# A change to a kernel

A Trainium2 kernel in Tile. Each change is traced through the code before it is run; then its result is given, and at the end why.

## The inputs

From the reference program:

~~~python
D_MODEL = 1024
BATCH = 1
SEQ = 2048
DEPTH = 1
CHUNK = 64
Q_BLOCK = 128
NORM_EPS = 1e-6
MASK_VALUE = -1e30
TINY = 1e-30
MIX_WIDTH = D_MODEL
HGRN_HEADS = 4
HGRN_WIDTH = MIX_WIDTH // 4
HGRN_KEY_DIM = HGRN_WIDTH // HGRN_HEADS
HGRN_VAL_DIM = HGRN_WIDTH // HGRN_HEADS
POOL_WINDOWS = (2, 4, 8, 16)
POOL_GROUPS = len(POOL_WINDOWS)
POOL_WIDTH = MIX_WIDTH // 4
POOL_GROUP_DIM = POOL_WIDTH // POOL_GROUPS
FOX_HEADS = 8
FOX_WIDTH = MIX_WIDTH // 2
FOX_HEAD_DIM = FOX_WIDTH // FOX_HEADS
IN_WIDTHS = (HGRN_WIDTH, HGRN_WIDTH, HGRN_WIDTH, HGRN_WIDTH,
             POOL_WIDTH, POOL_WIDTH,
             FOX_WIDTH, FOX_WIDTH, FOX_WIDTH, FOX_WIDTH, FOX_HEADS)
IN_WIDTH = int(sum(IN_WIDTHS))
IN_SPLIT_POINTS = tuple(int(v) for v in np.cumsum(IN_WIDTHS)[:-1])
kernel_name = "hybrid_hgrn2_pool_fox_stream_encoder"
_drawn_inputs = setup_inputs
def setup_inputs(seed: int = 0) -> dict:
    key = jax.random.key(seed)
    ks = jax.random.split(key, 11)
    f32 = jnp.float32
    x = jax.random.normal(ks[0], (BATCH, SEQ, D_MODEL), f32)
    lower_bounds = jax.random.normal(ks[1], (DEPTH, HGRN_WIDTH), f32)
    pre_norm_g = 1.0 + 0.05 * jax.random.normal(ks[2], (DEPTH, D_MODEL), f32)
    w_in = jax.random.normal(ks[3], (DEPTH, D_MODEL, IN_WIDTH), f32) * D_MODEL ** -0.5
    hgrn_norm_g = 1.0 + 0.05 * jax.random.normal(ks[4], (DEPTH, HGRN_WIDTH), f32)
    fox_f_bias = jax.random.uniform(ks[5], (DEPTH, FOX_HEADS), f32, minval=1.0, maxval=4.0)
    pool_w = jax.random.normal(ks[6], (DEPTH, POOL_GROUPS, POOL_GROUP_DIM, POOL_GROUP_DIM), f32) * POOL_GROUP_DIM ** -0.5
    pool_scale = jax.random.uniform(ks[7], (DEPTH, POOL_WIDTH), f32, minval=0.5, maxval=1.5)
    w_out = jax.random.normal(ks[8], (DEPTH, MIX_WIDTH, D_MODEL), f32) * MIX_WIDTH ** -0.5
    post_norm_g = 1.0 + 0.05 * jax.random.normal(ks[9], (DEPTH, D_MODEL), f32)
    return {"x": x, "lower_bounds": lower_bounds, "pre_norm_g": pre_norm_g, "w_in": w_in,
            "hgrn_norm_g": hgrn_norm_g, "fox_f_bias": fox_f_bias, "pool_w": pool_w,
            "pool_scale": pool_scale, "w_out": w_out, "post_norm_g": post_norm_g}
def setup_inputs(seed=0):
    import zlib
    import numpy as np
    out = dict(_drawn_inputs(seed))
    spreads = {}
    factors = {}
    for name, (base, spread) in spreads.items():
        noise = np.random.default_rng([zlib.crc32(name.encode()), seed]).standard_normal(out[name].shape)
        drawn = base * np.exp(spread * noise) if base else spread * noise
        out[name] = __import__('jax').numpy.asarray(drawn.astype(out[name].dtype))
    for name, factor in factors.items():
        out[name] = (out[name] * factor).astype(out[name].dtype)
    return out
~~~

## The kernel

This version passes the check below. Parts that the changes do not touch are left out, as marked.

~~~python
import math
from contextlib import ExitStack
import concourse.bass as bass
import concourse.tile as tile
from concourse import mybir
from concourse.bass import ds, ts
from concourse.masks import make_identity
from concourse._compat import with_exitstack
F16 = mybir.dt.float16
BF16 = mybir.dt.bfloat16
F32 = mybir.dt.float32
I32 = mybir.dt.int32
I8 = mybir.dt.int8
AF = mybir.ActivationFunctionType
ALU = mybir.AluOpType
AX = mybir.AxisListType
PSUM = bass.MemoryType.PSUM
T = 2048
D = 1024
P = 128
NT = T // P
KC = D // P
GT = 512
NG = T // GT
EPS = 1e-6
TINY = 1e-30
SW = 256.0
SH = 16.0
INV = 1.0 / (SW * SH)
SM = 16.0
SV = 16.0
LEVELS = (64, 32, 16, 8, 4, 2)
WK = 2
NQ = 4
LEAD = 6
MTL = 3
BANKS = dict(mx=3, st=2, o=1, ty=2)
TAIL = (("ty", "ty"), ("st", "st"), ("mx", "mx"), ("mx", "o", "ty"))
GATE = 8
LAG = 4
GCPRE = 8
RATE = 0.45
POOL_LV = (64, 32, 16, 8, 4, 2)
LOGP = math.log(256.0)
NEG = -1e30
QA, FA, IA, GA, UB, GB, QC, KCOL, VC, GC, FC = (
    0, 256, 512, 768, 1024, 1280, 1536, 2048, 2560, 3072, 3584)
@with_exitstack
def kernel_body(
    ctx: ExitStack,
    tc: tile.TileContext,
    x, lower_bounds, pre_norm_g, w_in, hgrn_norm_g, fox_f_bias,
    pool_w, pool_scale, w_out, post_norm_g,
    out,
):
    nc = tc.nc
    V, S, G, PE = nc.vector, nc.scalar, nc.gpsimd, nc.tensor
# ... lines 58 to 61 left out
    cp = ctx.enter_context(tc.tile_pool(name="cp", bufs=1))
    spool = ctx.enter_context(tc.tile_pool(name="spool", bufs=3))
    S.preload_act_table_set("natural_log_exp_and_others")
    idf = cp.tile([P, P], F32, tag="idf", name="idf")
    make_identity(nc, idf)
    cneg = cp.tile([P, 8], F32, tag="cneg", name="cneg")
    G.memset(cneg, -0.5)
    g256 = cp.tile([P, KC], F32, tag="g256", name="g256")
    nc.scalar.dma_start(g256, pre_norm_g.rearrange("o (k p) -> p (o k)", p=P), allow_slow_non_contiguous=True)
    V.tensor_scalar(g256, g256, SW, None, op0=ALU.mult)
    fcs = cp.tile([P, NT, 8], F32, tag="fcs", name="fcs")
    chi = cp.tile([P, P], F16, tag="chi", name="chi")
    clo = cp.tile([P, P], F16, tag="clo", name="clo")
    biasg = cp.tile([P, NG, P], F32, tag="biasg", name="biasg")
    cref8 = cp.tile([P, NG, 8], F32, tag="cref8", name="cref8")
    qh_d = tc.dram_tile([4, P, T], F16, name="qh_d")
    ql_d = tc.dram_tile([4, P, T], F16, name="ql_d")
    kh_d = tc.dram_tile([4, P, T], F16, name="kh_d")
    kl_d = tc.dram_tile([4, P, T], F16, name="kl_d")
    na_d = tc.dram_tile([T, 256], F32, name="na_d")
    gc_d = tc.dram_tile([T, 512], F32, name="gc_d")
    c_d = tc.dram_tile([4, 8, T], F16, name="c_d")
    mh_d = tc.dram_tile([T, 6 * P], F16, name="mh_d")
    ml_d = tc.dram_tile([T, 6 * P], F16, name="ml_d")
    bh_d = tc.dram_tile([NT, P, 2, P], F16, name="bh_d")
    bl_d = tc.dram_tile([NT, P, 2, P], F16, name="bl_d")
    state = {"step": 0}
    phA = ExitStack()
    hpool = ctx.enter_context(tc.tile_pool(name="hpool", bufs=1, reuse_waits="tile"))
    wpool = phA.enter_context(tc.tile_pool(name="wpool", bufs=3, reuse_waits="tile"))
    phP = ExitStack()
    psA = phP.enter_context(tc.tile_pool(name="psA", bufs=1, space=PSUM, reuse_waits="tile"))
    def big(i, name):
        return hpool.tile([P, KC, T // 2], F16, tag=f"big{i}", name=name)
    hTs = [(big(2 * i, f"hTh{i}"), big(2 * i + 1, f"hTl{i}")) for i in range(2)]
    def h_at(t0, n):
        i, o = divmod(t0, T // 2)
        return hTs[i][0][:, :, o:o + n], hTs[i][1][:, :, o:o + n]
    def pj(name):
        return psA.tile([P, 512], F32, tag="pj", name=name, bufs=2)
    def pm(name):
        return psA.tile([P, 512], F32, tag="pm", name=name, bufs=6)
    ordered = [True]
    def sp(ins):
        if ordered[0]:
            tc.keep_in_program_order(ins)
        return ins
    def w_parts(segs, name, pool=None, hi_eng=None, stage=None, extra=0):
        n = sum(w for _, w in segs)
        pool = pool or wpool
        wh = pool.tile([P, KC, n + extra], F16, tag="wh", name=f"wh_{name}")
        wl = pool.tile([P, KC, n + extra], F16, tag="wl", name=f"wl_{name}")
        staged = {}
        def load(q):
            if stage:
                st = stage(f"wst_{name}_{q}").rearrange("p (k n) -> p k n", k=WK)
            else:
                st = wpool.tile([P, WK, n], F32, tag="wst", name=f"wst_{name}_{q}", bufs=3)
            o = 0
            for c0, w in segs:
                sp(nc.sync.dma_start(st[:, :, o:o + w],
                                     win[q * WK * P:(q + 1) * WK * P, c0:c0 + w].rearrange("(k p) c -> p k c", p=P)))
                o += w
            staged[q] = st
        def halves(q):
            st = staged.pop(q)
            for kk in range(WK):
                k = q * WK + kk
                if hi_eng is None:
                    sp(S.activation(wh[:, k, :n], st[:, kk, :], AF.Copy, bias=0.0, scale=g256[:, k:k + 1]))
                else:
                    sp(hi_eng.tensor_scalar(wh[:, k, :n], st[:, kk, :], g256[:, k:k + 1], 1.0, op0=ALU.mult, op1=ALU.mult))
                sp(V.scalar_tensor_tensor(wl[:, k, :n], st[:, kk, :], g256[:, k:k + 1], wh[:, k, :n],
                                          op0=ALU.mult, op1=ALU.subtract))
        return (wh, wl), load, halves
    def load_w(segs, name, pool=None):
        w, load, halves = w_parts(segs, name, pool)
        for q in range(KC // WK):
            load(q)
            halves(q)
        return w
    def proj_cm(ps, w, c0, g):
        wh, wl = w
        hh, hl = h_at(g * GT, GT)
        i = 0
        for a, b in ((wh, hh), (wl, hh), (wh, hl)):
            for k in range(KC):
                PE.matmul(ps, a[:, k, c0:c0 + P], b[:, k, :], start=i == 0, stop=i == 3 * KC - 1)
                i += 1
    def proj_tm(ps, w, c0, n, t):
        wh, wl = w
        hh, hl = h_at(t * P, P)
        order = [(k, a, b) for k in range(KC) for a, b in ((hh, wh), (hh, wl), (hl, wh))]
        if t < 4:
            order.sort(key=lambda o: o[1] is hl)
        for i, (k, a, b) in enumerate(order):
            PE.matmul(ps, a[:, k, :], b[:, k, c0:c0 + n], start=i == 0, stop=i == 3 * KC - 1)
    last_pow = [None]
    xts = {}
    def x_dma(xpool, t, tag="xt"):
        xt = (xpool if tag == "xt" else ap).tile([P, D], F32, tag=tag, name=f"xt{t}", bufs=2)
        sp(nc.sync.dma_start(xt, xf[t * P:(t + 1) * P, :]))
        xts[t] = xt
    def x_parts(xpool, t, tag="xt"):
# ... lines 166 to 168 left out
        ss = xpool.tile([P, 4], F32, tag="ss", name=f"ss{t}", bufs=2)
        xh = xpool.tile([P, D], F16, tag="xh", name=f"xh{t}", bufs=2)
        xl = xpool.tile([P, D], F16, tag="xl", name=f"xl{t}", bufs=2)
        hh, hl = h_at(t * P, P)
        sp(S.activation(xh.bitcast(BF16), xt, AF.Square, bias=0.0, scale=1.0, accum_out=ss[:, 0:1]))
# ... lines 174 to 177 left out
        sp(S.activation(xh, xt, AF.Copy, bias=0.0, scale=ss[:, 2:3]))
# ... lines 179 to 183 left out
    def x_load(xpool, t, tag="xt"):
        for _ in x_parts(xpool, t, tag):
            pass
    xs = ExitStack()
    ap = xs.enter_context(tc.tile_pool(name="apool", bufs=2, side="right", reuse_waits="tile"))
    def tok_i(t, wi, va):
        tt = t % 4
        pi = pj(f"pi{t}")
        proj_tm(pi[:, :264], wi, 0, 264, t)
        sp(S.activation(va[:, tt, :], pi[:, :256], AF.Copy, bias=0.0, scale=INV))
        sp(S.activation(fcs[:, t, :], pi[:, 256:264], AF.Copy, bias=0.0, scale=INV))
    def t512(tag, nm, bufs=2):
        return ap.tile([P, GT], F32, tag=tag, name=nm, bufs=bufs)
    def tmp(nm):
        return t512("tmp", nm, 4)
    def hgrn_f(g, ct, wf, bank=None):
# ... lines 200 to 204 left out
        S.activation(E, pf, AF.Abs, bias=0.0, scale=INV)
        S.activation(z, pf, AF.Copy, bias=0.0, scale=INV)
        S.activation(E, E, AF.Exp, bias=0.0, scale=-1.0)
        S.activation(E, E, AF.Ln, bias=1.0, scale=1.0)
        sg = tmp(f"sg{u}")
        V.scalar_tensor_tensor(sg, z, 0.0, E, op0=ALU.min, op1=ALU.subtract)
        E1 = V if g == 0 else G
        E1.tensor_tensor(z, sg, z, op=ALU.subtract)
        S.activation(z, z, AF.Exp, bias=0.0, scale=1.0)
# ... lines 214 to 216 left out
        S.activation(E, E, AF.Exp, bias=0.0, scale=-1.0)
        S.activation(E, E, AF.Ln, bias=lbt[:, 4 + ct:5 + ct], scale=lbt[:, 2 + ct:3 + ct])
        V.tensor_tensor(E, E, sg, op=ALU.add)
        V.tensor_scalar(E, E, lbt[:, 6 + ct:7 + ct], None, op0=ALU.max)
        b = t512("b", f"b{u}")
        V.tensor_tensor_scan(b, d0, E, initial=0.0, op0=ALU.mult, op1=ALU.add)
# ... lines 223 to 227 left out
        S.activation(k_d, lfo, AF.Exp, bias=0.0, scale=-1.0)
        S.activation(q_d, lfo, AF.Exp, bias=0.0, scale=1.0)
# ... lines 230 to 233 left out
        S.activation(kk, kk, AF.Exp, bias=0.0, scale=1.0)
        G.tensor_tensor(kk, kk, k, op=ALU.mult)
        e = t512("qhat", f"qhat{u}")
        S.activation(e, b, AF.Exp, bias=0.0, scale=1.0)
        el = ap.tile([P, 4], F32, tag="el", name=f"el{u}", bufs=2)
# ... lines 239 to 247 left out
        S.activation(th, pq, AF.Exp, bias=0.0, scale=-INV)
        V.tensor_scalar(th, th, 1e37, 1.0, op0=ALU.min, op1=ALU.add)
        V.reciprocal(th, th)
        qs = t512("qs", f"qs{u}")
        V.tensor_tensor(qs, th, pq, op=ALU.mult)
# ... lines 253 to 255 left out
    def run(steps):
        for _ in steps:
            pass
    def hgrn_unit(g, ct, va):
# ... lines 260 to 262 left out
        at = ap.tile([P, 2, 4, P], F32, tag="at", name=f"at{u}", bufs=2)
# ... lines 264 to 275 left out
        S.activation(khT, pk, AF.Copy, bias=0.0, scale=1.0)
        yield "B"
        for li, h in enumerate(LEVELS):
            X = t512("X", f"X{u}_{h}", 4)
            Z = Zs[zc[0] % NZ]
# ... lines 281 to 283 left out
            n = GT // (2 * h)
            mid = bv[:, :, 0, h - 1:h].to_broadcast([P, n, h])
            E1 = G if h in POOL_LV else V
            E1.tensor_tensor(Xv[:, :, 1, :], bv[:, :, 1, :], mid, op=ALU.subtract)
            E1.tensor_tensor(Xv[:, :, 0, :], mid, bv[:, :, 0, :], op=ALU.subtract)
            S.activation(X, X, AF.Exp, bias=0.0, scale=1.0)
            qv = qs.rearrange("p (t n two h) -> p t n two h", t=4, two=2, h=h)
# ... lines 291 to 293 left out
            for hh in range(2):
                r = slice(64 * hh, 64 * hh + 64)
                V.tensor_tensor(Z[r, :, hh, :].rearrange("p t (n h) -> p t n h", h=h), X5[r, :, :, 1, :], qv[r, :, :, 1, :], op=ALU.mult)
            pl = pm(f"pl{u}_{h}")
            plv = pl.rearrange("p (t u c) -> p t u c", t=4, u=2)
            for tt in range(4):
                PE.matmul(plv[:, tt].rearrange("p u c -> p (u c)"), X[:, tt * P:(tt + 1) * P], Z[:, tt].rearrange("p u c -> p (u c)"),
                          start=tt == 0, stop=tt == 3, skip_group_check=True)
            nb = 64 // h
            for hh in range(2):
                dst = at[:, hh].rearrange("p t (n two h) -> p t n two h", two=2, h=h)[:, :, :, 1, :]
                V.copy_predicated(dst, masks[h].rearrange("p (n h) -> p n h", h=h).unsqueeze(1).to_broadcast([P, 4, nb, h]),
                                  plv[:, :, hh].rearrange("p t (n h) -> p t n h", h=h))
            if li == 1:
                pu = pm(f"pu{u}")
                for tt in range(4):
                    PE.matmul(pu[:, tt * P:(tt + 1) * P], khT[:, tt * P:(tt + 1) * P], va[:, tt, ct * P:(ct + 1) * P],
                              start=tt == 0, stop=tt == 3, skip_group_check=True)
                olds = []
                for tt in range(4):
                    old = Sst[ct][Scur[ct] % NS]
                    Scur[ct] += 1
                    new = Sst[ct][Scur[ct] % NS]
                    olds.append(old)
                    for hh in range(2):
                        r = slice(64 * hh, 64 * hh + 64)
                        V.scalar_tensor_tensor(new[r, r], old[r, r], f["el"][r, tt:tt + 1],
                                               pu[r, tt * P + 64 * hh:tt * P + 64 * hh + 64], op0=ALU.mult, op1=ALU.add)
            if li == 3:
                po = pm(f"po{u}")
                for tt in range(4):
                    PE.matmul(po[:, tt * P:(tt + 1) * P], f["qh"][:, tt * P:(tt + 1) * P], olds[tt], start=tt == 0, stop=False,
                              skip_group_check=True)
            if li % 2 == 1:
                yield "L"
        for tt in range(4):
            for hh in range(2):
                c = 64 * hh
                PE.matmul(po[:, tt * P + c:tt * P + c + 64], at[:, hh, tt, :], va[:, tt, ct * P + c:ct * P + c + 64],
                          start=False, stop=(tt == 3 and hh == 1), skip_group_check=True)
        sq = tmp(f"sq{u}")
        S.activation(sq, po, AF.Square, bias=0.0, scale=1.0)
        rs = ap.tile([P, 16], F32, tag="rs", name=f"rs{u}", bufs=2)
        V.tensor_reduce(rs[:, 0:8], sq.rearrange("p (u v) -> p u v", v=64), op=ALU.add, axis=AX.X)
        V.tensor_scalar(rs[:, 0:8], rs[:, 0:8], 1.0 / 64, EPS / (INV * INV), op0=ALU.mult, op1=ALU.add)
        G.tensor_tensor(rs[:, 8:16], rs[:, 0:8], cneg, op=ALU.pow)
        ma = t512("ma", f"ma{u}", 1)
        V.tensor_tensor(ma.rearrange("p (u v) -> p u v", v=64), po.rearrange("p (u v) -> p u v", v=64),
                        rs[:, 8:16].unsqueeze(2).to_broadcast([P, 8, 64]), op=ALU.mult)
        nc.sync.dma_start(na_d[g * GT:(g + 1) * GT, ct * P:(ct + 1) * P].rearrange("(t p) c -> p t c", p=P),
                          ma.rearrange("p (t c) -> p t c", t=4))
        yield "D"
    def split(pool, src, scale, nm, n=GT):
        hi = pool.tile([P, GT], F16, tag="sph", name=f"{nm}h")[:, :n]
        lo = pool.tile([P, GT], F16, tag="spl", name=f"{nm}l")[:, :n]
        S.activation(hi, src, AF.Copy, bias=0.0, scale=scale)
        if scale == 1.0:
            V.tensor_tensor(lo, src, hi, op=ALU.subtract)
        else:
            V.scalar_tensor_tensor(lo, src, scale, hi, op0=ALU.mult, op1=ALU.subtract)
        return hi, lo
    def store_cm(src, ct, g):
        for v, dst in zip(split(spool, src, 1.0, f"mb{ct}_{g}_"), (bh_d, bl_d)):
            nc.sync.dma_start(dst[4 * g:4 * g + 4, :, ct, :].rearrange("t p c -> p t c"),
                              v.rearrange("p (t c) -> p t c", t=4))
    def store_tm(src, slot, g):
        for v, dst in zip(split(spool, src, 1.0, f"mx{slot}_{g}_"), (mh_d, ml_d)):
            nc.sync.dma_start(dst[g * GT:(g + 1) * GT, slot * P:(slot + 1) * P].rearrange("(t p) c -> p t c", p=P),
                              v.rearrange("p (t c) -> p t c", t=4))
    def kq_chunk(nm, half, c, g, w, hd, ld):
        ps = pj(f"p{nm}{half}{c}{g}")
        proj_cm(ps, w, c * P, g)
        hi, lo = split(spool, ps, INV, f"{nm}{half}{c}{g}")
        ct = 2 * half + c
        nc.sync.dma_start(hd[ct, :, g * GT:(g + 1) * GT], hi)
        nc.sync.dma_start(ld[ct, :, g * GT:(g + 1) * GT], lo)
    def kq_blocks():
        todo = [("k", KCOL, 1, kh_d, kl_d), ("q", QC, 0, qh_d, ql_d), ("q", QC, 1, qh_d, ql_d)]
        ws = [load_w([(todo[0][1] + 256, 256)], "k1")]
        yield
        for n, (nm, base, half, hd, ld) in enumerate(todo):
            if n + 1 < len(todo):
                nx = todo[n + 1]
                ws.append(load_w([(nx[1] + 256 * nx[2], 256)], f"{nx[0]}{nx[2]}"))
            else:
                ws.append(load_w([(GA, 256)], "ga"))
            for c in range(2):
                for g in range(NG):
                    kq_chunk(nm, half, c, g, ws[n], hd, ld)
                    yield
        state["wga"] = ws[-1]
    xstk = ExitStack()
    gwp = xstk.enter_context(tc.tile_pool(name="gwp", bufs=1, side="right", reuse_waits="tile"))
    xpool = xstk.enter_context(tc.tile_pool(name="xpool", bufs=2, side="right", reuse_waits="tile"))
    units = [(g, ct) for g in range(NG) for ct in range(2)]
    def new_tokens(g):
        return ap.tile([P, 4, 256], F32, tag="va", name=f"va{g}", bufs=2)
    toks = {0: new_tokens(0)}
    x_dma(xpool, 0)
    wi, load, halves = w_parts([(IA, 256)], "i", hi_eng=G, stage=tmp, extra=8)
# ... lines 394 to 406 left out
    halves(1)
    sp(V.tensor_tensor(wfc, wfc, g256.unsqueeze(2).to_broadcast([P, KC, 8]), op=ALU.mult))
    sp(V.tensor_copy(wi[0][:, :, 256:264], wfc))
    sp(V.tensor_tensor(wi[1][:, :, 256:264], wfc, wi[0][:, :, 256:264], op=ALU.subtract))
    next(x1)
    halves(2)
# ... lines 413 to 437 left out
    lbt = ap.tile([P, 8], F32, tag="lbt", name="lbt", bufs=1)
    nc.sync.dma_start(lbt[:, 0:2], lower_bounds.rearrange("o (c p) -> p (o c)", p=P), allow_slow_non_contiguous=True)
    lb_e = ap.tile([P, 2], F32, tag="lb_e", name="lb_e", bufs=1)
    V.tensor_tensor(lb_e, lbt[:, 0:2], lbt[:, 0:2], op=ALU.subtract)
    S.activation(lb_e, lb_e, AF.Exp, bias=0.0, scale=1.0)
    lb_r = ap.tile([P, 2], F32, tag="lb_r", name="lb_r", bufs=1)
    V.reciprocal(lb_r, lb_e)
    V.tensor_tensor(lb_e, lb_e, lb_r, op=ALU.mult)
# ... lines 446 to 449 left out
    S.activation(lb_e, lb_e, AF.Ln, bias=0.0, scale=1.0)
    S.activation(lb_r, lb_r, AF.Ln, bias=0.0, scale=2.0 ** 50)
# ... lines 452 to 457 left out
    d0 = ap.tile([P, GT], F32, tag="d0", name="d0", bufs=1)
    G.memset(d0, 1.0)
    G.memset(d0.rearrange("p (n t) -> p n t", t=P)[:, :, 0:1], 0.0)
    odd = ap.tile([P, 2], F32, tag="odd", name="odd", bufs=1)
# ... lines 462 to 464 left out
    for h in LEVELS:
        m = ap.tile([P, 64], I8, tag=f"m{h}", name=f"m{h}", bufs=1)
        nb = 64 // h
        G.memset(m, 1)
        G.affine_select(out=m, in_=m, pattern=[[-2 * h, nb], [0, h]], compare_op=ALU.is_ge,
                        fill=0, base=0, channel_multiplier=1)
        G.affine_select(out=m, in_=m, pattern=[[2 * h, nb], [0, h]], compare_op=ALU.is_ge,
                        fill=0, base=h - 1, channel_multiplier=-1)
        masks[h] = m
    mdiag = ap.tile([P, P], F32, tag="mdiag", name="mdiag", bufs=1)
    G.memset(mdiag, 1.0)
    G.affine_select(out=mdiag, in_=mdiag, pattern=[[-2, 64], [0, 2]], compare_op=ALU.is_ge,
                    fill=0.0, base=0, channel_multiplier=1)
    G.affine_select(out=mdiag, in_=mdiag, pattern=[[1, P]], compare_op=ALU.is_ge,
                    fill=0.0, base=0, channel_multiplier=-1)
    idh = cp.tile([P, P], F16, tag="idh", name="idh")
    V.tensor_copy(idh, idf)
    idb = cp.tile([P, P], BF16, tag="idb", name="idb")
    V.tensor_copy(idb, idf)
    negq = cp.tile([P, P], BF16, tag="negq", name="negq")
    G.memset(negq, 0.0)
    G.affine_select(out=negq, in_=negq, pattern=[[-1, P]], compare_op=ALU.is_ge,
                    fill=NEG, base=0, channel_multiplier=1)
    negk = cp.tile([P, P], BF16, tag="negk", name="negk")
    G.memset(negk, 0.0)
    G.affine_select(out=negk, in_=negk, pattern=[[1, P]], compare_op=ALU.is_ge,
                    fill=NEG, base=0, channel_multiplier=-1)
    NS = 5
    Sst, Scur = [], [0, 0]
    for ct in range(2):
        Sst.append([])
        for i in range(NS):
            s0 = ap.tile([P, P], F32, tag=f"S{ct}_{i}", name=f"S{ct}_{i}", bufs=1)
            V.memset(s0, 0.0)
            Sst[ct].append(s0)
    NZ = 3
    Zs = []
    for i in range(NZ):
        z = ap.tile([P, 4, 2, 64], F32, tag=f"Z{i}", name=f"Z{i}", bufs=1)
# ... lines 504 to 589 left out
    vp = ctx.enter_context(tc.tile_pool(name="vp", bufs=1, side="right", reuse_waits="tile"))
    Vt = vp.tile([P, NT, 8, 130], F16, tag="Vt", name="Vt")
    G.memset(Vt[:, :, :, 64:65], SV)
    K2, KA = [None] * NG, [None] * NG
    for c in range(2):
        K2[c] = vp.tile([P, 8, GT], F16, tag=f"K2_{c}", name=f"K2_{c}")
        KA[c] = vp.tile([P, 8, GT], F16, tag=f"KA_{c}", name=f"KA_{c}")
    QMs, QQs, QBs = [], [], []
    for i in range(NQ):
        qm = vp.tile([P, GT], F16, tag=f"QM{i}", name=f"QM{i}")
        G.memset(qm[64:68], 256.0)
        G.memset(qm[64:66], 0.0)
        qb = vp.tile([P, GT], F16, tag=f"QB{i}", name=f"QB{i}")
# ... lines 603 to 605 left out
        QQs.append(vp.tile([P, GT], F16, tag=f"QQ{i}", name=f"QQ{i}"))
    bs = ExitStack()
    fp = bs.enter_context(tc.tile_pool(name="fpool", bufs=1, side="right", reuse_waits="tile"))
    def fgates():
        fb = fp.tile([P, 8], F32, tag="fb", name="fb")
        nc.sync.dma_start(fb, fox_f_bias[0:1, :].to_broadcast([P, 8]))
        iot = fp.tile([P, P], I32, tag="iot", name="iot")
        G.iota(iot, pattern=[[1, P]], base=P, channel_multiplier=-1)
        V.tensor_scalar(iot, iot, 7, None, op0=ALU.bitwise_and)
        dlt = fp.tile([P, P], F32, tag="dlt", name="dlt")
        V.tensor_scalar(dlt, iot, 0, None, op0=ALU.is_equal)
        A0 = fp.tile([P, P], F32, tag="A0", name="A0")
        G.affine_select(out=A0, in_=dlt, pattern=[[1, P]], compare_op=ALU.is_ge, fill=0.0, base=-8, channel_multiplier=-1)
        V.tensor_tensor(fcs, fcs, fb.unsqueeze(1).to_broadcast([P, NT, 8]), op=ALU.add)
        fz = fcs.rearrange("p n h -> p (n h)")
        ea = fp.tile([P, P], F32, tag="ea", name="ea")
        S.activation(ea, fz, AF.Abs, bias=0.0, scale=1.0)
        S.activation(ea, ea, AF.Exp, bias=0.0, scale=-1.0)
        S.activation(ea, ea, AF.Ln, bias=1.0, scale=1.0)
        V.scalar_tensor_tensor(ea, fz, 0.0, ea, op0=ALU.min, op1=ALU.subtract)
        c256 = fp.tile([P, P], F16, tag="c256", name="c256")
        G.memset(c256, 256.0)
        Bs, Ls = [], []
        for g in range(NG):
            Bg = fp.tile([P, P], F32, tag=f"B{g}", name=f"B{g}")
            G.affine_select(out=Bg, in_=dlt, pattern=[[0, P]], compare_op=ALU.is_ge, fill=0.0,
                            base=32 * g - 1, channel_multiplier=-1)
            Lg = fp.tile([P, P], F32, tag=f"L{g}", name=f"L{g}")
            V.tensor_tensor(Lg, A0, Bg, op=ALU.subtract)
            Bs.append(Bg)
            Ls.append(Lg)
        ones = fp.tile([P, P], F32, tag="ones", name="ones")
        G.memset(ones, 1.0)
# ... lines 639 to 641 left out
        lfT = fp.tile([P, P], F32, tag="lfT", name="lfT")
        V.tensor_copy(lfT, p1[:, :P])
        cw = fp.tile([P, P], F32, tag="cw", name="cw")
        V.tensor_tensor_scan(cw, ones, lfT, initial=0.0, op0=ALU.mult, op1=ALU.add)
        totb = fp.tile([P, P], F32, tag="totb", name="totb")
        V.tensor_scalar(totb, ones, cw[:, P - 1:P], None, op0=ALU.mult)
# ... lines 648 to 650 left out
        for g in range(NG):
            PE.matmul(pdl[:, g:g + 1], Ls[g], totb[:, 0:1], start=g == 0, stop=g == NG - 1, skip_group_check=True)
            PE.matmul(pcr[:, 8 * g:8 * g + 8], totb, Bs[g][:, 0:8], start=g == 0, stop=g == NG - 1, skip_group_check=True)
        dl = fp.tile([P, NG], F32, tag="dl", name="dl")
        V.tensor_copy(dl, pdl[:, :NG])
        V.tensor_scalar(cref8.rearrange("p g h -> p (g h)"), pcr[:, :32], 8.0, None, op0=ALU.mult)
        crs = []
        for g in range(NG):
            cr = fp.tile([P, P], F32, tag=f"crel{g}", name=f"crel{g}")
            V.tensor_scalar(cr, cw, dl[:, g:g + 1], None, op0=ALU.add)
            crs.append(cr)
        c32 = fp.tile([P, P], F32, tag="c32", name="c32")
        V.tensor_scalar(c32, crs[0], -1.0 / 32, None, op0=ALU.mult)
        V.tensor_copy(chi, c32)
        V.tensor_tensor(clo, c32, chi, op=ALU.subtract)
        for i, src in enumerate((c256, c256, chi, clo)):
            nc.sync.dma_start(c_d[i].rearrange("h (t c) -> t h c", c=P), src)
        yield
        pb = pm("pbias")
        for g in range(NG):
            PE.transpose(pb[:, g * P:(g + 1) * P], crs[g], idf)
        V.tensor_scalar(biasg.rearrange("p g c -> p (g c)"), pb, -1.0, LOGP, op0=ALU.mult, op1=ALU.add)
        yield
    fg = fgates()
    i = 0
    for _ in kq:
# ... lines 677 to 679 left out
    for _ in fg:
        pass
    bs.close()
    bp = bs.enter_context(tc.tile_pool(name="bpool", bufs=2, side="right", reuse_waits="tile"))
    pscl = bp.tile([P, 2], F32, tag="pscl", name="pscl", bufs=1)
    nc.sync.dma_start(pscl, pool_scale.rearrange("o (c p) -> p (o c)", p=P), allow_slow_non_contiguous=True)
    V.tensor_scalar(pscl, pscl, SM * INV * 0.5, None, op0=ALU.mult)
    def kload(c):
        tok = ds(c * GT, GT)
        nc.sync.dma_start(KA[c][64:68], c_d[:, :, tok])
        nc.sync.dma_start(KA[c][0:64], kh_d[:, :, tok].rearrange("c (e p) t -> p (c e) t", p=64))
        nc.sync.dma_start(K2[c][0:64], kh_d[:, :, tok].rearrange("c (e p) t -> p (c e) t", p=64))
        nc.sync.dma_start(K2[c][64:128], kl_d[:, :, tok].rearrange("c (e p) t -> p (c e) t", p=64))
    def v_block(half):
        w = load_w([(VC + 256 * half, 256)], f"v{half}") if half else wv0
        for t in range(NT):
            ps = pj(f"pv{half}_{t}")
            proj_tm(ps[:, :256], w, 0, 256, t)
            pv = ps[:, :256].rearrange("p (h d) -> p h d", d=64)
            vh = Vt[:, t, 4 * half:4 * half + 4, 0:64]
            S.activation(vh, pv, AF.Copy, bias=0.0, scale=INV * SV)
            V.scalar_tensor_tensor(Vt[:, t, 4 * half:4 * half + 4, 65:129], pv, INV * SV, vh, op0=ALU.mult, op1=ALU.subtract)
            yield
    def pool_block(wu, wgb):
        later = None
        for ct in range(2):
            pw = bp.tile([P, P], F32, tag="pw", name=f"pw{ct}", bufs=2)
            V.memset(pw, 0.0)
            for q in range(2):
                nc.sync.dma_start(pw[64 * q:64 * q + 64, 64 * q:64 * q + 64], pool_w[0, 2 * ct + q])
            wins = (2, 4) if ct == 0 else (8, 16)
            cor = bp.tile([P, 16], F32, tag="cor", name=f"cor{ct}", bufs=2)
            G.iota(cor, pattern=[[1, 16]], base=1, channel_multiplier=0, allow_small_or_imprecise_dtypes=True)
            invw = bp.tile([P, 1], F32, tag="invw", name=f"invw{ct}", bufs=2)
            for q in range(2):
                r = slice(64 * q, 64 * q + 64)
                V.tensor_scalar(cor[r], cor[r], float(wins[q]), 1.0 / wins[q], op0=ALU.min, op1=ALU.mult)
                V.memset(invw[r], 1.0 / wins[q])
            V.reciprocal(cor, cor)
            carry = None
            for g in range(NG):
                pu = pj(f"pu{ct}{g}")
                proj_cm(pu, wu, ct * P, g)
                ut = bp.tile([P, 16 + GT], F32, tag="ut", name=f"ut{ct}{g}", bufs=2)
                if g == 0:
                    V.memset(ut[:, 0:16], 0.0)
                else:
                    V.tensor_copy(ut[:, 0:16], carry[:, GT:GT + 16])
                S.activation(ut[:, 16:], pu, AF.Copy, bias=0.0, scale=INV)
                carry = ut
                cur, n = ut, 16 + GT
                accs = {}
                wd = 1
                while wd < wins[1]:
                    nx = bp.tile([P, 16 + GT], F32, tag=f"acc{wd.bit_length() % 2}", name=f"acc{ct}{g}_{wd}", bufs=1)
                    s0 = 2 * wd - 1
                    G.tensor_tensor(nx[:, s0:], cur[:, s0:], cur[:, s0 - wd:n - wd], op=ALU.add)
                    wd *= 2
                    accs[wd] = nx
                    cur = nx
                po = bp.tile([P, GT], F32, tag="po", name=f"po{ct}{g}", bufs=2)
                for q in range(2):
                    r = slice(64 * q, 64 * q + 64)
                    src = accs[wins[q]]
                    if g == 0:
                        V.tensor_tensor(src[r, 16:32], src[r, 16:32], cor[r], op=ALU.mult)
                    V.scalar_tensor_tensor(po[r], src[r, 16:], invw[r], ut[r, 16:], op0=ALU.mult, op1=ALU.subtract)
                pg = pj(f"pgb{ct}{g}")
                proj_cm(pg, wgb, ct * P, g)
                gt = bp.tile([P, GT], F32, tag="gtb", name=f"gtb{ct}{g}", bufs=2)
                S.activation(gt, pg, AF.Tanh, bias=0.0, scale=INV * 0.5)
                V.scalar_tensor_tensor(gt, gt, 1.0, pg, op0=ALU.add, op1=ALU.mult)
                if later:
                    later()
                def later(ct=ct, g=g, po=po, gt=gt, pw=pw):
                    pp = pm(f"pp{ct}{g}")
                    PE.matmul(pp, pw, po, start=True, stop=True)
                    mb = bp.tile([P, GT], F32, tag="mb", name=f"mb{ct}{g}", bufs=1)
                    V.scalar_tensor_tensor(mb, pp, pscl[:, ct:ct + 1], gt, op0=ALU.mult, op1=ALU.mult)
                    store_cm(mb, ct, g)
                yield
        yield
        later()
    wv0 = load_w([(VC, 256)], "v0")
    gnb = bp.tile([P, 256], F32, tag="gnb", name="gnb", bufs=1)
    nc.sync.dma_start(gnb, hgrn_norm_g[0:1, :].to_broadcast([P, 256]))
    V.tensor_scalar(gnb, gnb, SM * INV * 0.5, None, op0=ALU.mult)
    for t in range(NT):
        rows = slice(t * P, (t + 1) * P)
        na = bp.tile([P, 256], F32, tag="na", name=f"na{t}", bufs=2)
        nc.sync.dma_start(na, na_d[rows, :])
        pg = pj(f"pga{t}")
        proj_tm(pg[:, :256], state["wga"], 0, 256, t)
        ga = bp.tile([P, 256], F32, tag="ga", name=f"ga{t}", bufs=1)
        S.activation(ga, pg[:, :256], AF.Tanh, bias=0.0, scale=INV * 0.5)
        V.scalar_tensor_tensor(ga, ga, 1.0, pg[:, :256], op0=ALU.add, op1=ALU.mult)
        G.tensor_tensor(na, na, gnb, op=ALU.mult)
        V.tensor_tensor(na, na, ga, op=ALU.mult)
        for v, dst in zip(split(spool, na, 1.0, f"mxa{t}_", 256), (mh_d, ml_d)):
            nc.sync.dma_start(dst[rows, 0:256], v[:, 0:256])
    for half in range(2):
        for _ in v_block(half):
            pass
    kload(0)
    kload(1)
    wu = load_w([(UB, 256)], "u")
    wgb = load_w([(GB, 256)], "gb")
    for _ in pool_block(wu, wgb):
        pass
    wgc = [load_w([(GC + 256 * half, 256)], f"gc{half}") for half in range(2)]
    bs.close()
    phP.close()
    wk = ctx.enter_context(tc.tile_pool(name="wk", bufs=2, side="right", reuse_waits="tile"))
    psB = ctx.enter_context(tc.tile_pool(name="psB", bufs=1, space=PSUM, reuse_waits="tile"))
    def bank(tag, name):
        return psB.tile([P, 512], F32, tag=tag, name=name, bufs=BANKS[tag])
    def gc_steps():
        for t in range(NT):
            for half in range(2):
                ps = bank("ty", f"pgc{half}_{t}")
                proj_tm(ps[:, :256], wgc[half], 0, 256, t)
                gt = wk.tile([P, 256], F32, tag="gtc", name=f"gtc{half}_{t}", bufs=2)
                S.activation(gt, ps[:, :256], AF.Tanh, bias=0.0, scale=INV * 0.5)
                V.scalar_tensor_tensor(gt, gt, 1.0, ps[:, :256], op0=ALU.add, op1=ALU.mult)
                nc.sync.dma_start(gc_d[t * P:(t + 1) * P, 256 * half:256 * half + 256], gt)
                yield
    lz = {}
    def wo_steps():
        woh, wol = big(0, "woh"), big(1, "wol")
        lz["woh"], lz["wol"] = woh, wol
        for k in range(KC):
            kr = (0, 1, 4, 5, 6, 7, 2, 3)[k]
            for q in range(2):
                cs = slice(512 * q, 512 * q + 512)
                st = wpool.tile([P, 512], F32, tag="wst", name=f"wo{k}_{q}", bufs=3)
                nc.sync.dma_start(st, wout[kr * P:(kr + 1) * P, cs])
                S.activation(woh[:, k, cs], st, AF.Copy, bias=0.0, scale=SW)
                V.scalar_tensor_tensor(wol[:, k, cs], st, SW, woh[:, k, cs], op0=ALU.mult, op1=ALU.subtract)
                yield
    def open_late():
        phA.close()
        kp = ctx.enter_context(tc.tile_pool(name="kp", bufs=1, reuse_waits="tile"))
        lz["kp"] = kp
        lz["gpo"] = kp.tile([P, D], F32, tag="gpo", name="gpo")
        for c in range(2, NG):
            kb = big(c, f"K_{c}")
            K2[c] = kb[:, 0:4, :].rearrange("p k (two t) -> p (k two) t", two=2)
            KA[c] = kb[:, 4:8, :].rearrange("p k (two t) -> p (k two) t", two=2)
            kload(c)
            if c == 2:
                out_loads(0)
                nc.sync.dma_start(lz["gpo"], post_norm_g[0:1, :].to_broadcast([P, D]))
                for _ in range(GATE):
                    yield
    order = [(g, h) for g in range(NG) for h in range(8)]
    def max_steps():
        for n, (g, h) in enumerate(order):
            i = n % NQ
            r = slice(64 * (h % 2), 64 * (h % 2) + 64)
            tok = ds(g * GT, GT)
            nc.sync.dma_start(QMs[i][0:64], qh_d[h // 2, r, tok])
            nc.sync.dma_start(QQs[i][0:64], qh_d[h // 2, r, tok])
            nc.sync.dma_start(QQs[i][64:128], qh_d[h // 2, r, tok])
            nc.sync.dma_start(QBs[i][0:64], ql_d[h // 2, r, tok])
            M = wk.tile([P, 4, 4], F32, tag="M", name=f"M{g}_{h}", bufs=2) if g else None
            Mf = wk.tile([P, 4], F32, tag="Mf", name=f"Mf{g}_{h}", bufs=2)
            left = MTL if n else 0
            for qi in range(4):
                for c in range(g + 1):
                    last = c == g
                    w = (qi + 1) * P if last else GT
                    mx = bank("mx", f"mx{g}_{h}_{qi}_{c}")
                    PE.matmul(mx[:, :w], QMs[i][:68, qi * P:(qi + 1) * P], KA[c][:68, h, :w], start=True, stop=not last)
                    if last:
                        PE.matmul(mx[:, w - P:w], idb, negq, start=False, stop=True)
                    dst = M[:, qi, c:c + 1] if g else Mf[:, qi:qi + 1]
                    V.tensor_reduce(dst, mx[:, :w], op=ALU.max, axis=AX.X)
                    left -= 1
                    if left == 0:
                        mt()
                    yield n
            if g > 0:
                V.tensor_reduce(Mf, M[:, :, :g + 1], op=ALU.max, axis=AX.X)
            V.tensor_scalar(Mf, Mf, cref8[:, g, h:h + 1], -1.0 / 256, op0=ALU.add, op1=ALU.mult)
            Mc = wk.tile([P, 4, 2], F16, tag="Mc", name=f"Mc{g}_{h}", bufs=2)
            V.tensor_copy(Mc[:, :, 0], Mf)
            V.tensor_tensor(Mc[:, :, 1], Mf, Mc[:, :, 0], op=ALU.subtract)
            yield n
            def mt(g=g, h=h, i=i, Mc=Mc):
                pt = bank("ty", f"mt{g}_{h}")
                for qi in range(4):
                    PE.matmul(pt[64:66, qi * P:(qi + 1) * P], Mc[:, qi, :], idh, start=qi == 0, stop=qi == 3,
                              skip_group_check=True)
                S.activation(QBs[i][64:66], pt[64:66], AF.Copy, bias=0.0, scale=1.0)
        for _ in range(MTL):
            yield n
        mt()
    def scores(n, g, h, j):
# ... lines 878 to 882 left out
        st = bank("st", f"st{g}_{h}_{j}")
# ... lines 884 to 887 left out
        pf = wk.tile([P, GT], F32, tag="pf", name=f"pf{g}_{h}_{j}", bufs=3)
        ph = wk.tile([P, GT], F16, tag="ph", name=f"ph{g}_{h}_{j}", bufs=6)
        pl = wk.tile([P, GT], F16, tag="pl", name=f"pl{g}_{h}_{j}", bufs=5)
        bias = biasg[:, g, 8 * j + h:8 * j + h + 1]
# ... lines 892 to 900 left out
    def values(n, g, h, j, ph, pl, q0):
# ... lines 902 to 912 left out
        if h % 2 == 0:
            state["oc"] = wk.tile([P, 4, P], F32, tag="oc", name=f"oc{g}_{h}", bufs=2)
            state["gt"] = wk.tile([P, 4, P], F32, tag="gt", name=f"gtl{g}_{h}", bufs=1)
            nc.sync.dma_start(state["gt"], gc_d[g * GT:(g + 1) * GT, (h // 2) * P:(h // 2 + 1) * P].rearrange("(q p) c -> p q c", p=P))
        oc, gt = state["oc"], state["gt"]
        rl = wk.tile([P, 4], F32, tag="rl", name=f"rl{g}_{h}", bufs=2)
        V.reciprocal(rl, pov[:, :, 64])
        V.tensor_scalar(rl, rl, SM * INV * 0.5, None, op0=ALU.mult)
        cs = slice(64 * (h % 2), 64 * (h % 2) + 64)
# ... lines 922 to 926 left out
    def out_loads(t):
        kp = lz["kp"]
        mh = kp.tile([P, KC, P], F16, tag="mh", name=f"mh{t}", bufs=2)
        ml = kp.tile([P, KC, P], F16, tag="ml", name=f"ml{t}", bufs=2)
        for m, src, srcb in ((mh, mh_d, bh_d), (ml, ml_d, bl_d)):
            nc.sync.dma_start_transpose(m[:, 0:6, :], src[t * P:(t + 1) * P, :])
            nc.sync.dma_start(m[:, 6:8, :], srcb[t])
        xr = kp.tile([P, D], F32, tag="xr", name=f"xr{t}", bufs=2)
        nc.sync.dma_start(xr, xf[t * P:(t + 1) * P, :])
        lz[t] = mh, ml, xr
    def out_tile(t, tags):
        kp, woh, wol, gpo = lz["kp"], lz["woh"], lz["wol"], lz["gpo"]
        mh, ml, xr = lz.pop(t)
        ss = kp.tile([P, 6], F32, tag="oss", name=f"oss{t}", bufs=2)
        yt = kp.tile([P, D], F32, tag="yt", name=f"yt{t}", bufs=2)
        cuts = (0, 512, 896, 1024) if t == NT - 1 else (0, 512, 1024)
        for q in range(len(cuts) - 1):
            w = cuts[q + 1] - cuts[q]
            py = bank(tags[q], f"y{t}_{q}")[:, :w]
            i = 0
            cs = slice(cuts[q], cuts[q + 1])
            for k in range(KC):
                for a, b in ((mh, woh), (mh, wol), (ml, woh)):
                    PE.matmul(py, a[:, k, :], b[:, k, cs], start=i == 0, stop=i == 3 * KC - 1)
                    i += 1
                if k < KC - 1:
# ... lines 953 to 955 left out
            junk = kp.tile([P, GT], BF16, tag="junk", name=f"ojunk{t}_{q}", bufs=1)
            S.activation(junk[:, :w], py, AF.Square, bias=0.0, scale=1.0, accum_out=ss[:, q:q + 1])
            V.tensor_tensor(yt[:, cs], py, gpo[:, cs], op=ALU.mult)
            yield
        for q in range(1, len(cuts) - 1):
            V.tensor_tensor(ss[:, q:q + 1], ss[:, q - 1:q], ss[:, q:q + 1], op=ALU.add)
        V.tensor_scalar(ss[:, 4:5], ss[:, q:q + 1], 1.0 / D, EPS * (SM * SW) ** 2, op0=ALU.mult, op1=ALU.add)
        G.tensor_tensor(ss[:, 5:6], ss[:, 4:5], cneg[:, 0:1], op=ALU.pow)
        n = 2 if t == NT - 1 else 1
        for c in range(n):
            cs = slice(c * D // n, (c + 1) * D // n)
            V.scalar_tensor_tensor(yt[:, cs], yt[:, cs], ss[:, 5:6], xr[:, cs], op0=ALU.mult, op1=ALU.add)
            nc.sync.dma_start(outf[t * P:(t + 1) * P, cs], yt[:, cs])
    def out_steps():
        for t in range(NT):
            tail = t >= NT - 4
            tags = TAIL[t % 4] if tail else ("ty", "ty")
            while t // 4 >= state["done"]:
                yield False
            if t and t % 4 == 0:
                out_loads(t)
                for _ in range(4):
                    yield False
            for _ in out_tile(t, tags):
                yield True
    state["done"] = 0
    maxs = max_steps()
    outs = out_steps()
    gcs = gc_steps()
    pend = []
    durs = [4 * g + 4 for g, h in order]
    starts = [sum(durs[:n]) for n in range(len(order))]
    deadlines = []
    for n in range(len(order)):
        d0_ = durs[max(n - 1, 0)]
        y = durs[n] + 1 + (MTL + 1 if n == len(order) - 1 else 0)
        for k in range(y):
            deadlines.append(starts[n] - d0_ - LEAD + (k + 1) * d0_ / y)
    credit = 0.0
    def pop_value():
        a = pend.pop(0)
        values(*a)
        n, g, h, j = a[:4]
        if h == 7 and j == 4 * g + 3:
            state["closing"] = (state["step"] + 10, g)
    def fillers():
        wos = None
        for i, _ in enumerate(gcs):
            yield 1.5
            if i >= NT:
                wos = wos or wo_steps()
                next(wos, None)
        for _ in wos:
            yield 0.0
        for _ in open_late():
            yield None
        for got in outs:
            yield 0.64 if got else None
    fill = fillers()
    for _ in range(GCPRE):
        next(fill)
    step = 0
    for n, (g, h) in enumerate(order):
        for j in range(4 * g + 4):
            while deadlines and deadlines[0] <= step:
                deadlines.pop(0)
                next(maxs, None)
            pend.append((n, g, h, j) + scores(n, g, h, j))
            if "closing" in state and state["step"] >= state["closing"][0]:
                state["done"] = state.pop("closing")[1] + 1
            credit += RATE
            while credit > 0.0:
                cost = next(fill, None)
                if cost is None:
                    credit = 0.0
                else:
                    credit -= cost
            if len(pend) > LAG:
                pop_value()
            step += 1
    while pend:
        pop_value()
    state["done"] = NG
    for _ in outs:
        pass
_INS = ['x', 'lower_bounds', 'pre_norm_g', 'w_in', 'hgrn_norm_g', 'fox_f_bias', 'pool_w', 'pool_scale', 'w_out', 'post_norm_g']
_OUTS = [((1, 2048, 1024), 'float32')]
def kernel(**inputs):
# ... lines 1044 to 1050 left out
    for name in _INS:
        a = _np.ascontiguousarray(inputs[name])
        arrays[f"in_{name}_dram"] = a
        args.append(nc.dram_tensor(f"in_{name}_dram", a.shape, _mybir.dt.from_np(a.dtype), kind="ExternalInput").ap())
    for i, (shape, dtype) in enumerate(_OUTS):
        dt = _mybir.dt.from_np(_np.dtype(dtype))
        args.append(nc.dram_tensor(f"out_{i}_dram", shape, dt, kind="ExternalOutput").ap())
# ... lines 1058 to 1063 left out
~~~

## The check

Each version is built for the chip and then run in the instruction-level simulator with its race detector on. The run must end, and the outputs must be finite and agree with the reference within bounds. A version can fail by a data race, a semaphore race, a deadlock, NaN or inf, wrong values, a read of memory that it has not written, or a refusal by the build. The simulator fills memory that was never written with NaN and refuses most reads of bytes that still belong to an earlier tile. Tile gives a tile its slot at its first write; tiles of one tag take their slots in the order in which the code first writes them, while other ready work may be reordered; a deadlock over slots is found when the kernel is built. The race detector takes semaphore waits and drains, with what follows from them, as order. Queue order serves between TensorE's matmuls and transposes, except in the row-tile case below; on another engine it does not order a compute instruction's write after an earlier compute instruction's read, whatever the distance. It also counts as data races, when nothing orders them, two engines on one PSUM bank and 32-partition quadrant, reads included; two matmuls from different row tiles of one tiling mode into one bank and quadrant; and two Pool instructions in which different Q7 cores both read or both write the same 16 partitions, the cores being counted from each operand's start partition. A wait on an engine's compute instruction covers its earlier compute instructions. Most reads of SBUF or PSUM bytes last written under another tensor's name are refused, padding included.

## Change 1, to the kernel above

~~~diff
--- before.py
+++ after.py
@@ -40,6 +40,7 @@
 LAG = 4
 GCPRE = 8
 RATE = 0.45
+GATE_COST = 0.85
 POOL_LV = (64, 32, 16, 8, 4, 2)
 LOGP = math.log(256.0)
 NEG = -1e30
@@ -376,12 +377,12 @@
                 nx = todo[n + 1]
                 ws.append(load_w([(nx[1] + 256 * nx[2], 256)], f"{nx[0]}{nx[2]}"))
             else:
-                ws.append(load_w([(GA, 256)], "ga"))
+                ws.append(load_w([(VC, 256)], "v0"))
             for c in range(2):
                 for g in range(NG):
                     kq_chunk(nm, half, c, g, ws[n], hd, ld)
                     yield
-        state["wga"] = ws[-1]
+        state["wv0"] = ws[-1]
     xstk = ExitStack()
     gwp = xstk.enter_context(tc.tile_pool(name="gwp", bufs=1, side="right", reuse_waits="tile"))
     xpool = xstk.enter_context(tc.tile_pool(name="xpool", bufs=2, side="right", reuse_waits="tile"))
@@ -760,23 +761,7 @@
                 yield
         yield
         later()
-    wv0 = load_w([(VC, 256)], "v0")
-    gnb = bp.tile([P, 256], F32, tag="gnb", name="gnb", bufs=1)
-    nc.sync.dma_start(gnb, hgrn_norm_g[0:1, :].to_broadcast([P, 256]))
-    V.tensor_scalar(gnb, gnb, SM * INV * 0.5, None, op0=ALU.mult)
-    for t in range(NT):
-        rows = slice(t * P, (t + 1) * P)
-        na = bp.tile([P, 256], F32, tag="na", name=f"na{t}", bufs=2)
-        nc.sync.dma_start(na, na_d[rows, :])
-        pg = pj(f"pga{t}")
-        proj_tm(pg[:, :256], state["wga"], 0, 256, t)
-        ga = bp.tile([P, 256], F32, tag="ga", name=f"ga{t}", bufs=1)
-        S.activation(ga, pg[:, :256], AF.Tanh, bias=0.0, scale=INV * 0.5)
-        V.scalar_tensor_tensor(ga, ga, 1.0, pg[:, :256], op0=ALU.add, op1=ALU.mult)
-        G.tensor_tensor(na, na, gnb, op=ALU.mult)
-        V.tensor_tensor(na, na, ga, op=ALU.mult)
-        for v, dst in zip(split(spool, na, 1.0, f"mxa{t}_", 256), (mh_d, ml_d)):
-            nc.sync.dma_start(dst[rows, 0:256], v[:, 0:256])
+    wv0 = state["wv0"]
     for half in range(2):
         for _ in v_block(half):
             pass
@@ -786,6 +771,7 @@
     wgb = load_w([(GB, 256)], "gb")
     for _ in pool_block(wu, wgb):
         pass
+    wga = load_w([(GA, 256)], "ga")
     wgc = [load_w([(GC + 256 * half, 256)], f"gc{half}") for half in range(2)]
     bs.close()
     phP.close()
@@ -793,6 +779,24 @@
     psB = ctx.enter_context(tc.tile_pool(name="psB", bufs=1, space=PSUM, reuse_waits="tile"))
     def bank(tag, name):
         return psB.tile([P, 512], F32, tag=tag, name=name, bufs=BANKS[tag])
+    gnb = wk.tile([P, 256], F32, tag="gnb", name="gnb", bufs=1)
+    nc.sync.dma_start(gnb, hgrn_norm_g[0:1, :].to_broadcast([P, 256]))
+    V.tensor_scalar(gnb, gnb, SM * INV * 0.5, None, op0=ALU.mult)
+    def ga_steps():
+        for t in range(NT):
+            rows = slice(t * P, (t + 1) * P)
+            na = wk.tile([P, 256], F32, tag="na", name=f"na{t}", bufs=2)
+            nc.sync.dma_start(na, na_d[rows, :])
+            ps = bank("ty", f"pga{t}")
+            proj_tm(ps[:, :256], wga, 0, 256, t)
+            ga = wk.tile([P, 256], F32, tag="gtc", name=f"ga{t}", bufs=2)
+            S.activation(ga, ps[:, :256], AF.Tanh, bias=0.0, scale=INV * 0.5)
+            V.scalar_tensor_tensor(ga, ga, 1.0, ps[:, :256], op0=ALU.add, op1=ALU.mult)
+            G.tensor_tensor(na, na, gnb, op=ALU.mult)
+            G.tensor_tensor(na, na, ga, op=ALU.mult)
+            for v, dst in zip(split(spool, na, 1.0, f"mxa{t}_", 256), (mh_d, ml_d)):
+                nc.sync.dma_start(dst[rows, 0:256], v[:, 0:256])
+            yield
     def gc_steps():
         for t in range(NT):
             for half in range(2):
@@ -982,6 +986,7 @@
     maxs = max_steps()
     outs = out_steps()
     gcs = gc_steps()
+    gas = ga_steps()
     pend = []
     durs = [4 * g + 4 for g, h in order]
     starts = [sum(durs[:n]) for n in range(len(order))]
@@ -1000,8 +1005,10 @@
             state["closing"] = (state["step"] + 10, g)
     def fillers():
         wos = None
+        for _ in gas:
+            yield GATE_COST
         for i, _ in enumerate(gcs):
-            yield 1.5
+            yield GATE_COST
             if i >= NT:
                 wos = wos or wo_steps()
                 next(wos, None)
~~~

### Trace

1. The diff, hunk by hunk.
 - A constant `GATE_COST = 0.85` is added.
 - In `kq_blocks`, the last weight load becomes `(VC, 256)` "v0" in place of "ga". It uses wpool tags `wh`, `wl`, `wst`, and is kept in `state["wv0"]`.
 - The 16-trip loop that made `mh_d`/`ml_d` columns 0:256 leaves the `bp`/`psA` phase, with its `gnb`, `na`, `ga` tiles. `wv0` now comes from `state`.
 - `wga` is loaded after `pool_block`, before `wgc`.
 - `gnb` now lives in `wk`. `ga_steps` uses wk tags `na` (2) and `gtc` (2), PSUM tag `ty` (2), and spool through `split`.
 - `gas = ga_steps()` is created.
 - `fillers` runs all of `gas` before `gcs`, and the cost per gate step changes from 1.5 to 0.85.

2. Weight slots. `wh` and `wl` have `bufs=3`. From k1 on, the printed order of first writes is k1, q0, q1, v0, v1, u, gb, ga, gc0, gc1. Does `ga` need a slot whose reader comes later in the code? It takes the slot of v1, whose last reader is `v_block(1)`, already emitted. gc0 takes u's and gc1 takes gb's, both finished with `pool_block`. Then ga, gc0 and gc1 are live together, exactly three. v0 follows q1 and takes the slot of k1, read only in the first `kq_chunk` group. No cycle here.

3. Does v0 hold what `v_block(0)` expects? `w = ... if half else wv0` reads 256 columns from VC, with the same `g256` scale. `state["wv0"] = ws[-1]` runs when the generator finishes. The driver loop is partly left out (lines 677 to 679), but `state["wga"]` was set at the same point, and the new read sits after that loop as the old one did. The contents match.

4. Operands of `ga_steps`. `ps` is PSUM and is read by `S.activation` and by one V instruction as its only PSUM input. The two G instructions read `na`, `gnb` and `ga`, all SBUF, so Pool touches no PSUM. `ga` is [P,256] F32, the shape of the other `gtc` tiles. `proj_tm(ps[:, :256], wga, 0, 256, t)` fills 1 KiB of one bank. `gnb` is written by DMA and scaled before use. These operands are legal.

5. Tokens in `big0`/`big1`. `wo_steps` overwrites hTh0/hTl0, tokens 0 to 1023. It starts at `i >= NT`, that is gcs item 16, t=8 half 0, so the gc reads of t=0..7 are emitted before it. All 16 ga steps precede every gcs step, so the ga reads come before it too. The last item, i=31, makes the sixteenth `next(wos, None)`, and `wo_steps` has 8*2 = 16 bodies. Nothing is overwritten too early.

6. Is `KA[2]` set before `max_steps` indexes it? `starts[16]` = 8*4 + 8*8 = 96. The preceding duration is 8, so the head's deadlines begin just after 96-8-6 = 82. Its c=2 item is the third of 13, near 82 + 24/13 = 83.8. After the 8 prefills, 40 gate steps at 0.85 cost 34.0, and 34/0.45 = 75.6 steps. `open_late` then begins about step 75. The c=2 `kload` is emitted before the eight GATE yields, but c=3 comes after them. These yields are `None`, each clearing the credit, so they take one per step and c=3 arrives around step 84. `KA[3]` is needed only near `starts[24]` = 192. The old cost was 24*1.5/0.45 = 80 steps, so the new pace reaches this point slightly sooner.

7. `mh_d` columns 0:256 are now written during the attention phase. Their first reader is `out_loads(0)` inside `open_late`, after all of `gas`. That order holds.

8. `gc_d` has a reader in `values`: `nc.sync.dma_start(state["gt"], gc_d[g * GT:(g + 1) * GT, ...])`, guarded by `h % 2 == 0`. Who writes rows 0:512 before the first such read? Only `gc_steps` writes `gc_d`, one [128,256] block per step, t outer and half inner. Rows 0:512 need steps 0..7, and columns 0:128 need t=0..3 of half 0.

9. Before the change, `for _ in range(GCPRE): next(fill)` with GCPRE=8 ran precisely these: t=0..3 with both halves. After the change the same eight calls run `ga_steps` t=0..7, and write no byte of `gc_d`.

10. The loop by hand. Each step adds 0.45, then runs fillers while credit is above 0, then pops a value if `len(pend) > LAG`. With LAG=4 the first pop is at step 4, and value index k pops at step k+4. Lines 902 to 912 of `values` are left out, so whether the `gt` load occurs on each j or only on the head's final j cannot be seen. Even the latest case, g=0 h=0 j=3, is index 3 at step 7.

11. Filler calls through step 7: accumulated credit 8*0.45 = 3.6. Calls at 0.85 continue until the cost reaches it: four cost 3.4, five cost 4.25, so five calls. With the eight prefills that is 13 calls, all ga steps t=0..12. `gcs` has not begun. The load of `gc_d[0:512, 0:128]` is therefore emitted with no earlier writer at all.

12. Later heads of g=0. For h=2, index 11 pops at step 15: 7.2 of credit gives 9 calls, 17 in all, so one gc step; rows 128:512 are unwritten. For h=4, step 23: 10.8 gives 13 calls, 21 in all, five gc steps, so half 1 holds only t=0 and t=1. For h=6, step 31: 14.4 gives 17 calls, 25 in all, nine gc steps, enough. For g=1 h=0 the final j is index 39, step 43: 19.8 gives 24 calls, 32 in all, 16 gc steps, t=0..7, just enough.

13. Could dependency tracking rescue this? It follows the code's order of accesses. The reading DMA comes first and the writing DMA second, so at most the write is held behind the read. It cannot turn a later write into the reader's producer. `gc_d` is a fresh `dram_tile` with no other writer printed.

14. Weighing. Weight slots, token lifetime, `KA[2]` and the `mh_d` order all close. The `gc_d` read at or before step 7 is certain on every schedule, because it follows from emission order. The bytes have never been written at that point. NaN in the output would be its consequence, but the unwritten read comes first. The forecast is a read of never-written memory on the gate load of group 0, head 0.

Verdict before the run: it reads memory that it has not written, or goes out of bounds (chance of passing: 3 in 100).

### Result

The version was refused by the build.

~~~text
ValueError: Not enough space for pool "wk" with 28.3125 kb per partition, max_allocated=0 in MemoryType.SB. There was 25.90625 kb per partition left
  Pool allocated at kernel.py:778
  line 1066, in kernel: kernel_body(tc, *args)
~~~

## Trying a fix

Pool `wk` needs 28.3125 kb per partition and finds 25.90625. Its tags sum to that: `pf` 6, `ph` 6, `pl` 5, `oc` 4, `gt` 2, `gtc` 2, `M`, `Mf`, `Mc`, `rl` together 0.3125, and the new `gnb` 1 and `na` 2. The change's last two set the refusal off; before, 25.3125 fitted. A repair must free 2.40625 kb. Moving `na` alone leaves 26.3125, so `gtc` moves as well, both into wpool's `wst`: its three 2 kb slots have no weight loads left, and phA closes only after the last gate step. Steps 9 to 12 found the hidden second fault: `gas` ahead of `gcs`. Moving `gas` after gcs item 15 writes group 0's `gc_d` rows in the prefill and still precedes `wo_steps`.

~~~diff
--- before.py
+++ after.py
@@ -786,9 +786,9 @@
         for t in range(NT):
             rows = slice(t * P, (t + 1) * P)
-            na = wk.tile([P, 256], F32, tag="na", name=f"na{t}", bufs=2)
+            na = wpool.tile([P, 256], F32, tag="wst", name=f"na{t}", bufs=3)
             nc.sync.dma_start(na, na_d[rows, :])
             ps = bank("ty", f"pga{t}")
             proj_tm(ps[:, :256], wga, 0, 256, t)
-            ga = wk.tile([P, 256], F32, tag="gtc", name=f"ga{t}", bufs=2)
+            ga = wpool.tile([P, 256], F32, tag="wst", name=f"ga{t}", bufs=3)
             S.activation(ga, ps[:, :256], AF.Tanh, bias=0.0, scale=INV * 0.5)
             V.scalar_tensor_tensor(ga, ga, 1.0, ps[:, :256], op0=ALU.add, op1=ALU.mult)
@@ -803,5 +803,5 @@
                 ps = bank("ty", f"pgc{half}_{t}")
                 proj_tm(ps[:, :256], wgc[half], 0, 256, t)
-                gt = wk.tile([P, 256], F32, tag="gtc", name=f"gtc{half}_{t}", bufs=2)
+                gt = wpool.tile([P, 256], F32, tag="wst", name=f"gtc{half}_{t}", bufs=3)
                 S.activation(gt, ps[:, :256], AF.Tanh, bias=0.0, scale=INV * 0.5)
                 V.scalar_tensor_tensor(gt, gt, 1.0, ps[:, :256], op0=ALU.add, op1=ALU.mult)
@@ -1006,8 +1006,9 @@
     def fillers():
         wos = None
-        for _ in gas:
-            yield GATE_COST
         for i, _ in enumerate(gcs):
             yield GATE_COST
+            if i == NT - 1:
+                for _ in gas:
+                    yield GATE_COST
             if i >= NT:
                 wos = wos or wo_steps()
~~~

`wk` falls to 24.3125 kb, leaving 1.59375, and `wst` does not grow. The prefill writes `gc_d` rows 0:512; rows 512:1024 are complete after 16 calls, well before group 1's first pop at step 36. All 48 gate calls still end near step 75, before `KA[2]` is needed. Each ga step holds two of three `wst` slots, and their releases follow code order, so a deadlock is unlikely. The left-out lines of `values` are the remaining risk. Chance of passing: 88 in 100.

The patched version passed the check.

The run confirms that `wk` fits and the version passes; it was not run on a chip. The patch cures the shortage and keeps the change. No run tested the `gas` move alone, so the unwritten `gc_d` read is not shown. "have no weight loads left" is false: `wo_steps` still stages `wout` in `wst`. The patch gives up the gate tiles' separate slots, since gcs items 16 to 31 now share three with those loads.

## Why change 1 failed

Every pool still open shares one partition's space, and each of its tags costs its size times `bufs`. Before the change `gnb` and `na` sat in `bp`, whose space `bs.close()` gave back before `wk` opened. `wpool` gives nothing back by then, since `phA.close()` runs only in `open_late`. Its `wst` slots are therefore already paid for.

On a chip. The build refuses this version, so no program exists and nothing reaches a chip.

The trace in hindsight. No step visited the pool space. Step 1 listed the new `wk` tags, and step 4 closed `gnb` and `na` with "These operands are legal" without adding their bytes.

Beside `wk` stand `vp` 76.5, `hpool` 64, `wpool` 30.75, `spool` 6 and the printed part of `cp` 4.6875, together 181.9375 KiB. The Trainium skill's page on SBUF gives about 208 KiB usable, leaving at most about 26.06, too little for `wk`.

Steps 8 to 12 recount correctly, and an unwritten `gc_d` read looks likely, but no run showed it: the build stopped first. Step 14 was wrong to forecast it as the way in which this version fails. In the patched version the eight `GCPRE` calls write t=0..3 of both halves, and `gas` starts only at `i == NT - 1`.

To carry over. When tiles move from a pool that is closed early into one that lives beside long-held pools, add their bytes times `bufs` and sum every pool open at that point before tracing order.
